# A change to a kernel

A Trainium2 kernel in raw Bass. Each change is traced through the code before it is run; then its result is given, and at the end why.

## The inputs

From the reference program:

~~~python
D_MODEL = 1024
BATCH = 1
SEQ = 1024
DEPTH = 2
DEC_BATCH = 8
DEC_SEQ = 16
PAST_LEN = 2048
CHUNK = 64
N_MIXERS = 2
N_HGRN_LAYERS = (DEPTH + 1) // 2
N_DSA_LAYERS = DEPTH // 2
EPS = 1e-6
HG_HEADS = 8
HG_KDIM = 128
HG_VDIM = D_MODEL // HG_HEADS
HG_FDIM = HG_HEADS * HG_KDIM
HG_IN = 2 * HG_FDIM + 2 * D_MODEL
REC_BLOCK = 32
N_HEADS = 16
HEAD_DIM = D_MODEL // N_HEADS
N_KV_HEADS = 4
N_GROUPS = N_HEADS // N_KV_HEADS
IDX_HEADS = 8
IDX_DIM = 64
TOPK_MAX = 256
Q_BLOCK = 64
ROPE_THETA = 500000.0
DSA_IN = N_HEADS * HEAD_DIM + 2 * N_KV_HEADS * HEAD_DIM + IDX_HEADS * IDX_DIM + IDX_DIM + IDX_HEADS
D_FF = 2816
CONV_W = 3
kernel_name = 'hybrid_hgrn2_dsa_stream_step'
F32 = jnp.float32
_drawn_inputs = setup_inputs
def setup_inputs(seed: int = 0) -> dict:
    key = jax.random.key(seed)
    ks = jax.random.split(key, 22)
    def nrm(k, shape, scale):
        return jax.random.normal(k, shape, F32) * scale
    return {
        'x_prompt': nrm(ks[0], (BATCH, SEQ, D_MODEL), 1.0),
        'x_sample': nrm(ks[1], (DEC_BATCH, DEC_SEQ, D_MODEL), 1.0),
        'cache_k': nrm(ks[2], (N_DSA_LAYERS, DEC_BATCH, PAST_LEN, N_KV_HEADS, HEAD_DIM), 1.0),
        'cache_v': nrm(ks[3], (N_DSA_LAYERS, DEC_BATCH, PAST_LEN, N_KV_HEADS, HEAD_DIM), 1.0),
        'cache_kidx': nrm(ks[4], (N_DSA_LAYERS, DEC_BATCH, PAST_LEN, IDX_DIM), 1.0),
        'state_hgrn': nrm(ks[5], (N_HGRN_LAYERS, DEC_BATCH, HG_HEADS, HG_KDIM, HG_VDIM), 0.5),
        'state_conv': nrm(ks[6], (DEPTH, DEC_BATCH, CONV_W - 1, D_FF), 1.0),
        'norm_mix': 1.0 + nrm(ks[7], (DEPTH, D_MODEL), 0.02),
        'norm_ffn': 1.0 + nrm(ks[8], (DEPTH, D_MODEL), 0.02),
        'norm_final': 1.0 + nrm(ks[9], (D_MODEL,), 0.02),
        'hg_w_in': nrm(ks[10], (N_HGRN_LAYERS, D_MODEL, HG_IN), D_MODEL ** -0.5),
        'hg_lb': nrm(ks[11], (N_HGRN_LAYERS + 1, HG_FDIM), 0.1),
        'hg_norm': 1.0 + nrm(ks[12], (N_HGRN_LAYERS, HG_VDIM), 0.02),
        'hg_w_out': nrm(ks[13], (N_HGRN_LAYERS, D_MODEL, D_MODEL), D_MODEL ** -0.5),
        'ds_w_in': nrm(ks[14], (N_DSA_LAYERS, D_MODEL, DSA_IN), D_MODEL ** -0.5),
        'ds_kln_w': 1.0 + nrm(ks[15], (N_DSA_LAYERS, IDX_DIM), 0.02),
        'ds_kln_b': nrm(ks[16], (N_DSA_LAYERS, IDX_DIM), 0.02),
        'ds_w_out': nrm(ks[17], (N_DSA_LAYERS, N_HEADS * HEAD_DIM, D_MODEL), (N_HEADS * HEAD_DIM) ** -0.5),
        'ffn_w_in': nrm(ks[18], (DEPTH, D_MODEL, 2 * D_FF), D_MODEL ** -0.5),
        'ffn_conv_w': nrm(ks[19], (DEPTH, CONV_W, D_FF), CONV_W ** -0.5),
        'ffn_conv_b': nrm(ks[20], (DEPTH, D_FF), 0.02),
        'ffn_w_down': nrm(ks[21], (DEPTH, D_FF, D_MODEL), D_FF ** -0.5),
    }
def setup_inputs(seed=0):
    import zlib
    import numpy as np
    out = dict(_drawn_inputs(seed))
    spreads = {}
    factors = {'norm_final': 23.023,
     'hg_norm': 10.926,
     'ds_kln_w': 26.891,
     'ffn_conv_b': 3.391,
     'norm_ffn': 2.706,
     'ds_kln_b': 21.051,
     'cache_k': 5.077,
     'cache_v': 3.984,
     'cache_kidx': 4.284,
     'ds_w_out': 3.069}
    for name, (base, spread) in spreads.items():
        noise = np.random.default_rng([zlib.crc32(name.encode()), seed]).standard_normal(out[name].shape)
        drawn = base * np.exp(spread * noise) if base else spread * noise
        out[name] = __import__('jax').numpy.asarray(drawn.astype(out[name].dtype))
    for name, factor in factors.items():
        out[name] = (out[name] * factor).astype(out[name].dtype)
    return out
~~~

## The kernel

This version passes the check below. Parts that the changes do not touch are left out, as marked.

~~~python
import functools
from contextlib import ExitStack
import numpy as np
import concourse.bass as bass
from concourse import mybir
ALU = mybir.AluOpType
ACT = mybir.ActivationFunctionType
AX = mybir.AxisListType
F32 = mybir.dt.float32
F32R = mybir.dt.float32r
BF16 = mybir.dt.bfloat16
I32 = mybir.dt.int32
P = 128
# ... lines 14 to 16 left out
T_PROMPT = 1024
# ... lines 18 to 21 left out
NT = T // P
PT = NT - 1
# ... lines 24 to 26 left out
PAST = 2048
HEADS = 8
CH = 64
# ... lines 30 to 48 left out
        self.nc, self.at, self.end = nc, at, end
    def take(self, name, shape, dtype=F32, at=None):
        size = int(np.prod(shape[1:])) * (2 if dtype == BF16 else 4)
        size = (size + 31) // 32 * 32
        if at is None:
            at = self.at
            self.at += size
            assert self.at <= self.end, (name, self.at - self.end)
        t = self.nc.alloc_sbuf_tensor_at(name, list(shape), dtype, offset=at)
        t_at[name] = at
        return t
t_at = {}
# ... lines 61 to 68 left out
        self.blocks, self.groups = env["norms"] * G * KB, env["norms"] * G
# ... lines 70 to 125 left out
        take = Space(nc, env["free"], env["end"]).take
        sem = env["late_sem"]
# ... lines 128 to 188 left out
class Slabs:
    def __init__(self, nc, sem, tag, weights, first, n, ring, raw, hi, lo, tick, ahead=None):
# ... lines 191 to 221 left out
    def block(self, pe, out, slot, h_hi, h_lo, g):
        for kb in range(KB):
            last = self.product(pe, out, slot, kb * P, h_hi[:, kb, g * GT:(g + 1) * GT], h_lo[:, kb, g * GT:(g + 1) * GT],
                                kb == 0, kb == KB - 1)
        return last
def pieces(n):
    return [(a, min(a + BANK, n)) for a in range(0, n, BANK)]
def spread(ap, shape):
    return ap.broadcast_to(shape)
def hgrn_phase(nc, env, x):
    io, const, sem, tick = env["io"], env["const"], env["sem"], env["tick"]
    sp_ = Space(nc, env["free"], env["end"])
    take = sp_.take
# ... lines 235 to 266 left out
    with ExitStack() as ctx:
        lin = [ctx.enter_context(nc.psum_tensor(f"hg_lin{g}", [P, BANK], F32)) for g in range(G)]
# ... lines 269 to 271 left out
        consts_in = sem("hg_consts_in")
# ... lines 273 to 276 left out
        turned, turned_out = sem("hg_turned"), sem("hg_turned_out")
# ... lines 278 to 575 left out
        def _(pe):
            tk = tick["pe"]
            ident = const["ident"]
# ... lines 579 to 581 left out
            def body(h, par0):
# ... lines 583 to 585 left out
                if has(h, 1, 9):
# ... lines 587 to 593 left out
                    for c in range(NC):
                        rows, col = c % 2 * CH, c // 2 * CH
# ... lines 596 to 679 left out
def ffn_phase(nc, env, x, layer):
    io, const, sem, tick = env["io"], env["const"], env["sem"], env["tick"]
    tag = f"ff{layer}"
    sp_ = Space(nc, env["free"], env["end"])
    def take(name, shape, dtype=F32, at=None):
        return sp_.take(tag + name, shape, dtype, None if at is None else t_at[tag + at])
# ... lines 686 to 692 left out
    W_EXT = CONV_W - 1
    SEQ_EXT = DEC_T + W_EXT
# ... lines 695 to 707 left out
    with ExitStack() as ctx:
        lin = [ctx.enter_context(nc.psum_tensor(f"{tag}lin{g}", [P, BANK], F32)) for g in range(2 * G)]
# ... lines 710 to 719 left out
        consts_in = sem(tag + "_consts_in")
# ... lines 721 to 837 left out
        def _(dve):
# ... lines 839 to 851 left out
            def gate_rows(c, j):
# ... lines 853 to 855 left out
                for g in range(G):
                    hold(dve, W.units, units_before(c) + 6 * j + g + 1, tk)
                    a, b = g * GT, min((g + 1) * GT, T_PROMPT)
                    last = dve.tensor_tensor(a_ext[:, j, W_EXT + a:W_EXT + b], lin[g][:, 0:b - a], std[:, g, 0:b - a], ALU.mult)
                    if g == G - 1:
                        last = dve.tensor_tensor(seqs(a_ext[:, j, W_EXT + T_PROMPT:], SEQ_EXT)[:, :, W_EXT:],
                                                 seqs(lin[g][:, b - a:GT], DEC_T), seqs(std[:, g, b - a:GT], DEC_T), ALU.mult)
                    last.then_inc(a_out, 1)
            def convolve(c, j):
# ... lines 865 to 869 left out
                for tap in range(CONV_W):
# ... lines 871 to 873 left out
                    if tap == 0:
                        b = conv_p[:, blk, CONV_W:CONV_W + 1]
                        dve.tensor_scalar(dst_p, src_p, w, b, ALU.mult, ALU.add)
                        last = dve.tensor_scalar(dst_s, src_s, w, b, ALU.mult, ALU.add)
                    else:
                        dve.drain()
                        dve.scalar_tensor_tensor(dst_p, src_p, w, dst_p, ALU.mult, ALU.add)
                        last = dve.scalar_tensor_tensor(dst_s, src_s, w, dst_s, ALU.mult, ALU.add)
# ... lines 882 to 960 left out
HEAD_D = 64
N_HEADS = 16
N_KV = 4
GROUP = N_HEADS // N_KV
QB = N_HEADS // 2
IDX_H = 8
# ... lines 967 to 972 left out
A_KEYS = PAST + T_SAMPLE
# ... lines 974 to 980 left out
def dsa_slabs(i):
# ... lines 982 to 988 left out
    cols = [w[:, o4:o5], w[:, o4:o5], wi, w[:, o3:o4], w[:, o1:o2], w[:, o2:o3], w[:, :o1][:, head_order()]]
# ... lines 990 to 999 left out
    half = ROT // 2
# ... lines 1001 to 1005 left out
    rows = np.arange(P)
# ... lines 1007 to 1024 left out
    take = sp_.take
# ... lines 1026 to 1038 left out
    sem = env["late_sem"]
# ... lines 1040 to 1052 left out
def project_index_phase(nc, env, x):
    io, const, sem, tick = env["io"], env["const"], env["sem"], env["tick"]
# ... lines 1055 to 1058 left out
    take = sp_.take
    h_hi, h_lo = take("pj_h_hi", [P, KB, T], F32R), take("pj_h_lo", [P, KB, T], F32R)
    w_hi, w_lo = take("pj_w_hi", [P, 2, SLAB], F32R), take("pj_w_lo", [P, 2, SLAB], F32R)
    rows = take("pj_rows", [P, 3, T])
# ... lines 1063 to 1070 left out
    with ExitStack() as ctx:
        lin = [ctx.enter_context(nc.psum_tensor(f"pj_lin{g}", [P, BANK], F32)) for g in range(G)]
        lnb = [ctx.enter_context(nc.psum_tensor(f"pj_ln{g}", [P, BANK], F32)) for g in range(G)]
        W = Slabs(nc, sem, "pj", io["weights"], HG_SLABS + FFN_SLABS, INDEX_PROJ, 2, raw, w_hi, w_lo, tick, ahead)
        N = Scaled(ahead, x, env["gains"][:, 2], h_hi, h_lo)
        consts_in, ki_out = sem("pj_consts_in"), sem("pj_ki_out")
# ... lines 1077 to 1096 left out
        def _(act):
# ... lines 1098 to 1106 left out
            for s in range(INDEX_PROJ):
# ... lines 1108 to 1115 left out
                for g in range(G):
                    act.wait_ge(W.units, 3 * s + g + 1)
                    act.activation(rows[:, BUF[s], g * GT:(g + 1) * GT], lin[g][:, 0:GT], ACT.Copy).then_inc(evac, 1)
# ... lines 1119 to 1126 left out
                elif s == 3:
                    for g in range(G):
                        act.wait_ge(rt_turned, g + 1)
                        turned = lnb[g][:, 0:GT].rearrange("p (t c) -> p t c", c=P)[:, :, 0:IDX_H]
                        act.activation(rt[:, 0, 3 * g:3 * g + 3, :], turned, ACT.Copy)
                        act.activation(rt[:, 1, 3 * g:3 * g + 3, :], turned, ACT.Copy, scale=WI_SCALE).then_inc(rt_read, 1)
# ... lines 1133 to 1141 left out
        def _(dve):
# ... lines 1143 to 1154 left out
            dve.wait_ge(consts_in, 48)
# ... lines 1156 to 1159 left out
            for g in range(G):
                cols = slice(g * GT, (g + 1) * GT)
# ... lines 1162 to 1192 left out
                        i = pe.transpose(lnb[g][:, tile * P:(tile + 1) * P], src(g, tile), const["ident"][:, :])
# ... lines 1194 to 1216 left out
def project_attention_phase(nc, env, x):
    io, const, sem, tick = env["io"], env["const"], env["sem"], env["tick"]
    k_sb, v_sb, cos, sin, rt = env["k"], env["v"], env["cos"], env["sin"], env["rt"]
# ... lines 1220 to 1230 left out
    rows, swapped, roped = spare.take("pb_rows", [P, 2, T]), spare.take("pb_swapped", [P, T]), spare.take("pb_roped", [P, 2, T])
# ... lines 1232 to 1240 left out
    with ExitStack() as ctx:
        lin = [ctx.enter_context(nc.psum_tensor(f"pb_lin{n}", [P, BANK], F32)) for n in range(2 * G)]
# ... lines 1243 to 1254 left out
        def _(pool):
# ... lines 1256 to 1260 left out
            pool.dma_start(io["v_out"], v_sb[:, :, :]).then_inc(kv_out, 16)
# ... lines 1262 to 1265 left out
            for par in range(2):
                pool.wait_ge(q_out[par], 16 * QB // 2)
# ... lines 1268 to 1310 left out
        def _(dve):
# ... lines 1312 to 1326 left out
            scores = [score_p[:, score_at(t):score_at(t + 1)] for t in tiles]
            masks = [mask_p[:, mask_at(t):mask_at(t + 1)] for t in tiles]
            steps = list(range(IN_SELECT, BITS))
            parts = [(m, part) for m in range(2) for part in range(Search.PARTS)]
            def search_on():
# ... lines 1332 to 1334 left out
                for n in range(2):
                    if parts:
                        m, part = parts.pop(0)
# ... lines 1338 to 1378 left out
                                         rows[:, s % 2, (3 * g + tile) * P:(3 * g + tile + 1) * P], const["ident"][:, :])
# ... lines 1380 to 1414 left out
class Search:
    def __init__(self, take, tag="se"):
# ... lines 1417 to 1425 left out
    def tally(self, dve, scores, junk, m, one_row=False):
        at, score = m * scores[0].shape[1], scores[m]
        c = 0 if one_row else m
        dve.tensor_scalar(junk[:, at:at + score.shape[1]], score, self.cand[:, c:c + 1].bitcast(F32), 0.0, ALU.is_ge, ALU.add,
                          accum_out=self.count[:, m:m + 1])
# ... lines 1431 to 1439 left out
        for cols, bound, few in self.too_few(n):
# ... lines 1441 to 1460 left out
    PARTS = 4
# ... lines 1462 to 1479 left out
class SignSearch(Search):
# ... lines 1481 to 1485 left out
    def signs(self, act, score, junk, m):
        return act.activation(junk[:, 0:score.shape[1]], score, ACT.Sign, bias=self.cand[:, m:m + 1].bitcast(F32), scale=-1.0,
                              accum_out=self.count[:, m:m + 1])
# ... lines 1489 to 1506 left out
def select_phase(nc, env, x):
    io, sem, tick = env["io"], env["sem"], env["tick"]
# ... lines 1509 to 1514 left out
    take = sp_.take
# ... lines 1516 to 1520 left out
    keys = [take("se_keys0", [P, PAST])]
# ... lines 1522 to 1536 left out
    NCHK = len(chunks)
    units = [(b, c) for b in range(DEC_B) for c in range(NCHK)]
    with ExitStack() as ctx:
        bank = [ctx.enter_context(nc.psum_tensor(f"se_bank{n}", [P, BANK], F32)) for n in range(8)]
# ... lines 1541 to 1543 left out
        consts_in = sem("se_consts_in")
# ... lines 1545 to 1552 left out
        def _(sp):
            for dst, src in ((same_t[:, :], io["same_t"]), (own_b[:, :], io["own_b"]), (other[:, :], io["other"])):
                sp.dma_start(dst, src).then_inc(consts_in, 16)
            clear_spent(sp, env)
            for b in range(DEC_B):
# ... lines 1558 to 1561 left out
                sp.dma_start(keys[b % 2][:, :], io["cache_ki"][b]).then_inc(keys_in[b % 2], 16)
# ... lines 1563 to 1571 left out
        def _(pe):
            pe.wait_ge(w_rows_set, 1)
            pe.wait_ge(consts_in, 48)
# ... lines 1575 to 1577 left out
            for t in tiles:
                for h in range(IDX_H):
# ... lines 1580 to 1584 left out
                    cols = slice(t * P - Q0, (t + 1) * P - Q0)
# ... lines 1586 to 1616 left out
        def _(act):
            act.activation(ki_hi[:, :], ki[:, 0:T_PROMPT], ACT.Copy).then_inc(hi_set, 1)
            for n in range(IDX_B):
                act.activation(qi_hi[:, n], qi[:, n, Q0:T_PROMPT], ACT.Copy).then_inc(hi_set, 1)
# ... lines 1621 to 1643 left out
        def _(dve):
            dve.wait_ge(consts_in, 48)
# ... lines 1646 to 1671 left out
            for t in tiles:
                keys_n = (t + 1) * P
                score = score_p[:, score_at(t):score_at(t + 1)]
                for h in range(IDX_H):
# ... lines 1676 to 1680 left out
                    else:
                        dve.scalar_tensor_tensor(score, relu_p[:, n % 2, 0:keys_n], w, score, ALU.mult, ALU.add).then_inc(p_added, 1)
# ... lines 1683 to 1698 left out
                    decided += 1
            assert decided == SE_SIGNS
def attend_prompt_phase(nc, env, x):
    io, const, sem, tick = env["io"], env["const"], env["sem"], env["tick"]
    k_sb, v_sb, mask_p = env["k"], env["v"], env["mask_p"]
    mask_s, o_t, search, tail, other = env["mask_s"], env["o_t"], env["search"], env["tail"], env["other"]
    score_p, score_s = env["score_p"], env["score_s"]
    search_s, search_p = env["search_s"], env["search_p"]
    take = Space(nc, env["scores_end"], env["end"]).take
    ties_p = env["ties_p"]
    spent = Space(nc, t_at["score_p"] + 4 * score_at(SEARCHED[0][-1] + 1), t_at["score_s"]).take
# ... lines 1710 to 1720 stand in the diff
    sel_half = idle("ap_sel_half", [2 * GROUP, P])
# ... lines 1722 to 1733 stand in the diff
        qk_done, maxed, exped, turned, turned_out, pv_done = (
# ... lines 1735 to 1741 stand in the diff
            sp.dma_start(sel_half[:, :], io["sel_half"]).then_inc(consts_in, 16)
            sp.dma_start(own_head[:, :], io["own_head"]).then_inc(consts_in, 16)
            for t in range(PT):
# ... lines 1745 to 1753 stand in the diff
            pool.tensor_tensor(k_lo[:, :, 0:T_PROMPT], k_sb[:, :, 0:T_PROMPT], k_hi[:, :, :].bitcast(F32), ALU.subtract)
            for n, (t, j) in enumerate(blocks):
                pool.wait_ge(q_hi_set, n + 1)
# ... lines 1757 to 1820 stand in the diff
                act.wait_ge(o_set, u)
                act.activation(inv_of[:, :, :], ib[:, :].rearrange("p (j t) -> p j t", t=P), ACT.Copy).then_inc(inv_out, 1)
# ... lines 1823 to 1856 stand in the diff
                if part == 0:
                    search_s.above(dve, score_s[:, :], above, 0)
                elif part == 1:
                    search_s.settle(dve, score_s[:, :], above, 0)
                elif part < 2 + Search.PARTS:
                    search_s.finish_part(dve, score_s[:, :], mask_s[:, 0:S_KEYS], ties[:, :], 0, part - 2)
                else:
                    dve.tensor_copy(tail[:, :], mask_s[:, PAST:S_KEYS])
                    dve.drain()
                    dst = mask_s[:, PAST:A_KEYS].rearrange("p (b t) -> p b t", t=DEC_T)
                    dve.tensor_tensor(dst, spread(tail[:, :].unsqueeze(1), dst.shape), spread(other[:, :].unsqueeze(2), dst.shape),
                                      ALU.add)
            FINISH_PARTS = 3 + Search.PARTS
            def finish_prompt(m, part):
                t = SEARCHED[-1][m]
                score = score_p[:, score_at(t):score_at(t + 1)]
                if part == 0:
                    search_p.above(dve, score, above, m)
                elif part == 1:
                    search_p.settle(dve, score, above, m)
                else:
                    search_p.finish_part(dve, score, mask_p[:, mask_at(t):mask_at(t + 1)], ties_p[:, 0:score.shape[1]], m, part - 2)
            PROMPT_PARTS = [(m, part) for m in range(2) for part in range(2 + Search.PARTS)]
# ... lines 1880 to 1900 stand in the diff
            def spread_inv(u):
                dve.wait_ge(inv_turned, u + 1)
                dve.tensor_tensor(inv_rows[:, :, :], spread(ib[0:2 * GROUP, 0:P].unsqueeze(1), [2 * GROUP, GROUP, P]),
                                  spread(own_head[:, :].unsqueeze(2), [2 * GROUP, GROUP, P]), ALU.mult).then_inc(inv_rows_set, 1)
            def outputs(u):
                t, p = groups[u]
                dve.wait_ge(pv_done, u + 1)
# ... lines 1908 to 1923 stand in the diff
                    if at == SIGN_STEP - 1 and step < BITS - first_sample:
                        decide_samples(dve, env, first_sample + step)
                    part, at = divmod(u - 1, 2)
                    if at == 0 and 0 <= part < len(PROMPT_PARTS):
                        finish_prompt(*PROMPT_PARTS[part])
# ... lines 1929 to 1935 stand in the diff
    k_sb, v_sb, mask_s, o_t = env["k"], env["v"], env["mask_s"], env["o_t"]
    take = Space(nc, env["o_end"], env["end"]).take
    keys, vals = take("as_keys", [P, 2, PAST]), take("as_vals", [P, 2, PAST // P, N_KV * HEAD_D])
    probs, probs_t = take("as_probs", [P, 2, A_KEYS]), take("as_probs_t", [P, A_KEYS])
    q = take("as_q", [P, QB, T_SAMPLE])
    q_u = take("as_q_u", [P, 2, GROUP, DEC_T])
    rows_of = take("as_rows_of", [P, DEC_B, P], BF16)
    chunks = pieces(A_KEYS)
    NCHK = len(chunks)
    part_max, neg_max = take("as_part_max", [P, 2, NCHK]), take("as_neg_max", [P, 2, 1])
    total, inv = take("as_total", [P, 2, 1]), take("as_inv", [P, 2, 1])
    o = take("as_o", [P, P])
    tiles = [(a // P, e // P) for a, e in chunks]
    UNITS = 2 * DEC_B
    with ExitStack() as ctx:
        bank = [ctx.enter_context(nc.psum_tensor(f"as_bank{n}", [P, BANK], F32)) for n in range(8)]
        qk, tr, ob = bank[0:NCHK], bank[5:7], bank[7]
        consts_in = sem("as_consts_in")
        keys_in = [sem(f"as_keys_in{n}") for n in range(2)]
# ... lines 1955 to 1961 stand in the diff
            tk = tick["sp"]
            sp.dma_start(q[:, :, :], io["q_t"][:, :, T_PROMPT:T].rearrange("j p t -> p j t")).then_inc(consts_in, 16)
            sp.dma_start(rows_of[:, :, :], io["spread_b"]).then_inc(consts_in, 16)
            def load(b, par):
                for p in range(2):
                    if not isinstance(b, int):
                        hold(sp, qk_done, (b * 2 + (p - 1)) * NCHK, tk)
                    elif b:
                        sp.wait_ge(qk_done, (b * 2 + p - 1) * NCHK)
                    sp.dma_start(keys[:, p], io["cache_k"][b, p]).then_inc(keys_in[p], 16)
                if not (isinstance(b, int) and b < 2):
                    hold(sp, pv_done, b * 2 - 2, tk)
                sp.dma_start(vals[:, par], io["cache_v"][b]).then_inc(vals_in[par], 16)
            load(0, 0)
            load(1, 1)
# ... lines 1977 to 1982 stand in the diff
            def put_q(b):
                for p in range(2):
                    hold(pool, qk_done, (b * 2 + (p - 1)) * NCHK, tick["pool"])
                    pool.tensor_copy(q_u[:, p], q[:, GROUP * p:GROUP * (p + 1), :].rearrange("p g (b t) -> p g b t", t=DEC_T)[:, :, b, :])\
                        .then_inc(q_set, 1)
            put_q(0)
            with pool.Fori(1, DEC_B) as b:
                put_q(b)
        @block.tensor
        def _(pe):
            tk = tick["pe"]
            pe.wait_ge(consts_in, 32)
            def scores(u, b, p, vals_no, c):
                a, e = chunks[c]
                if c == 0:
                    hold(pe, q_set, u + 1, tk)
                    hold(pe, keys_in[p], (b + 1) * 16, tk)
                hold(pe, read, (u - 1) * NCHK + c + 1, tk)
                out = qk[c]
                pe.matmul(out[:, 0:e - a], rows_of[:, b, :], mask_s[:, a:e], start=True, stop=False)
                for half in range(2):
                    rows = slice(half * HEAD_D, (half + 1) * HEAD_D)
                    rhs = keys[rows, p, a:e] if c < NCHK - 1 else k_sb[rows, p, T_PROMPT:T]
                    i = pe.matmul(out[rows, 0:e - a], q_u[rows, p].rearrange("p g t -> p (g t)"), rhs, start=False, stop=True)
                i.then_inc(qk_done, 1)
            def turn(u, p, c):
                if c == 0:
                    hold(pe, exped, u + 1, tk)
                hold(pe, turned_out, u * NCHK + c - 1, tk)
                lo, hi = tiles[c]
                for n in range(lo, hi):
                    i = pe.transpose(tr[(c + p * NCHK) % 2][:, (n - lo) * P:(n - lo + 1) * P], probs[:, p, n * P:(n + 1) * P], const["ident"][:, :])
                i.then_inc(turned, 1)
            def values(u, b, p, par, vals_no):
                hold(pe, turned_out, (u + 1) * NCHK, tk)
                if p == 0:
                    hold(pe, vals_in[par], (vals_no + 1) * 16, tk)
                hold(pe, o_copied, u, tk)
                n = PAST // P
                for c in range(n + 1):
                    rhs = vals[:, par, c, p * P:(p + 1) * P] if c < n else v_sb[:, NT - 1, p * P:(p + 1) * P]
                    i = pe.matmul(ob[:, 0:P], probs_t[:, c * P:(c + 1) * P], rhs, start=c == 0, stop=c == n)
                i.then_inc(pv_done, 1)
            def turn_o(u):
                hold(pe, o_out, u + 1, tk)
                pe.transpose(ob[:, P:2 * P], o[:, :], const["ident"][:, :]).then_inc(o_turned, 1)
            def body(b, par, vals_no, first=False):
                for p in range(2):
                    u = b * 2 + p
                    for c in range(NCHK):
                        scores(u, b, p, vals_no, c)
                        if not (first and p == 0):
                            turn(u - 1, 1 - p, c)
                    if not (first and p == 0):
                        if p == 0:
                            values(u - 1, b - 1, 1, 1 - par, None)
# ... lines 2039 to 2051 left out
        def _(act):
            tk = tick["act"]
            def softmax(u, p):
                hold(act, maxed, u + 1, tk)
                act.activation(probs[:, p], probs[:, p], ACT.Exp, bias=neg_max[:, p], accum_out=total[:, p]).then_inc(exped, 1)
            def copy(u, p, c):
# ... lines 2058 to 2061 left out
                act.activation(probs_t[:, a:e], tr[(c + p * NCHK) % 2][:, 0:e - a], ACT.Copy).then_inc(turned_out, 1)
# ... lines 2063 to 2075 left out
        def _(dve):
            tk = tick["dve"]
            def maxima(u, p):
                for c, (a, e) in enumerate(chunks):
                    hold(dve, qk_done, u * NCHK + c + 1, tk)
                    if c == 0:
                        hold(dve, turned, (u - 1) * NCHK, tk)
                    dve.tensor_scalar(probs[:, p, a:e], qk[c][:, 0:e - a], 0.0, None, ALU.add, ALU.max,
                                      accum_out=part_max[:, p, c:c + 1]).then_inc(read, 1)
                dve.drain()
                dve.reduce_max(neg_max[:, p], part_max[:, p, :], AX.X)
                dve.drain()
                dve.tensor_scalar(neg_max[:, p], neg_max[:, p], -1.0, None, ALU.mult).then_inc(maxed, 1)
            def outputs(u, b, p):
                hold(dve, exped, u + 1, tk)
                dve.reciprocal(inv[:, p], total[:, p])
                hold(dve, pv_done, u + 1, tk)
                hold(dve, o_turned, u, tk)
                dve.drain()
                dve.tensor_scalar(o[:, :], ob[:, 0:P], inv[:, p], None, ALU.mult).then_inc(o_out, 1)
                hold(dve, o_turned, u + 1, tk)
                for half in range(2):
                    rows = slice(half * HEAD_D, (half + 1) * HEAD_D)
                    dst = o_t[rows, GROUP * p:GROUP * (p + 1), T_PROMPT:T].rearrange("p g (b t) -> p g b t", t=DEC_T)[:, :, b, :]
                    src = ob[rows, P + half * HEAD_D:P + (half + 1) * HEAD_D].rearrange("p (g t) -> p g t", t=DEC_T)
                    i = dve.tensor_copy(dst, src)
                i.then_inc(o_copied, 1)
# ... lines 2103 to 2112 left out
def attend_out_phase(nc, env, x):
    io, sem, tick, o_t = env["io"], env["sem"], env["tick"], env["o_t"]
    take = Space(nc, env["o_end"], env["end"]).take
# ... lines 2116 to 2120 left out
    with ExitStack() as ctx:
        lin = [ctx.enter_context(nc.psum_tensor(f"ao_lin{g}", [P, BANK], F32)) for g in range(G)]
# ... lines 2123 to 2139 left out
        def _(act):
# ... lines 2141 to 2144 left out
            for g in range(G):
                cols = slice(g * GT, (g + 1) * GT)
                act.activation(o_hi[:, :, cols], o_t[:, :, cols], ACT.Copy).then_inc(hi_set, 1)
# ... lines 2148 to 2156 left out
        def _(dve):
            for g in range(G):
                dve.wait_ge(hi_set, g + 1)
                cols = slice(g * GT, (g + 1) * GT)
                dve.tensor_tensor(o_lo[:, :, cols], o_t[:, :, cols], o_hi[:, :, cols].bitcast(F32), ALU.subtract).then_inc(lo_set, 1)
                if g == 0:
                    W.split_lo(dve, 0, 0, 0)
            for s in range(KB):
                if s + 1 < KB:
                    W.split_lo(dve, s + 1, (s + 1) % 2, (s + 1) % 2)
                for g in range(G):
                    dve.wait_ge(W.units, 3 * s + g + 1)
                    xs = x[:, s, g * GT:(g + 1) * GT]
                    dve.tensor_tensor(xs, xs, lin[g][:, 0:GT], ALU.add).then_inc(added, 1)
# ... lines 2171 to 2181 left out
def final_phase(nc, env, x):
    io, const, sem, tick = env["io"], env["const"], env["sem"], env["tick"]
    take = Space(nc, env["free"], env["end"]).take
# ... lines 2185 to 2187 left out
    PARTS = 2
    with ExitStack() as ctx:
        bank = [ctx.enter_context(nc.psum_tensor(f"fn_bank{g}", [P, BANK], F32)) for g in range(G)]
# ... lines 2191 to 2279 left out
def load_x(sp, io, x, x_in, g):
    cols = slice(g * GT, (g + 1) * GT)
    sp.dma_start(x[:, :, cols], io["x"][:, :, cols]).then_inc(x_in[g], 16)
def program(nc, io):
    io["q_t"] = nc.dram_tensor("q_t", (QB, P, T), F32, kind="Internal").ap()
    io["x_keep"] = nc.dram_tensor("x_keep", (P, KB, T), F32, kind="Internal").ap()
    with ExitStack() as ctx:
        sem = lambda name: ctx.enter_context(nc.semaphore(name))
        early = [ctx.enter_context(ExitStack()) for n in range(EARLY)]
        spent = [[] for n in range(EARLY)]
        def early_sem(n, name):
            spent[n].append(early[n].enter_context(nc.semaphore(name)))
# ... lines 2292 to 2295 left out
        ctx.enter_context(nc.sbuf_tensor("arena", [P, (end - free) // 4 - 16], F32))
        sp_ = Space(nc, free, end)
        x = sp_.take("x", [P, KB, T])
        const = {n: sp_.take("c_" + n, [P, P]) for n in ("ident", "ones", "ones_v")}
        gains = sp_.take("c_gains", [P, 5, KB])
        env = {"io": io, "const": const, "sem": sem, "tick": tick, "free": sp_.at, "end": end, "gains": gains,
# ... lines 2302 to 2306 left out
        consts_in = sem("consts_in")
        with nc.Block() as block:
            @block.sync
            def _(sp):
                load_x(sp, io, x, env["x_in"], 0)
                for n in const:
                    sp.dma_start(const[n][:, :], io[n]).then_inc(consts_in, 16)
                sp.dma_start(gains[:, :, :], io["gains"].rearrange("n p k -> p n k")).then_inc(consts_in, 16)
                sp.wait_ge(consts_in, 16 * (len(const) + 1))
        env["spent"] = spent
        for n, phase in enumerate(PHASES):
            env["sem"], env["phase"] = functools.partial(early_sem, n) if n < EARLY else sem, n
# ... lines 2319 to 2332 left out
    io = {name: nc.dram_tensor("in_" + name, a.shape, mybir.dt.from_np(a.dtype), kind="ExternalInput").ap()
          for name, a in arrays.items()}
    for name, shape in OUTS.items():
        io[name] = nc.dram_tensor("out_" + name, shape, F32, kind="ExternalOutput").ap()
# ... lines 2337 to 2348 left out
~~~

## The check

Each version is built for the chip and then run in the instruction-level simulator with its race detector on. The run must end, and the outputs must be finite and agree with the reference within bounds. A version can fail by a data race, a semaphore race, a deadlock, NaN or inf, wrong values, a read of memory that it has not written, or a refusal by the build. The simulator fills memory that was never written with NaN and refuses most reads of bytes that still belong to an earlier tile. The race detector takes semaphore waits and drains, with what follows from them, as order. Queue order serves between TensorE's matmuls and transposes, except in the row-tile case below; on another engine it does not order a compute instruction's write after an earlier compute instruction's read, whatever the distance. It also counts as data races, when nothing orders them, two engines on one PSUM bank and 32-partition quadrant, reads included; two matmuls from different row tiles of one tiling mode into one bank and quadrant; and two Pool instructions in which different Q7 cores both read or both write the same 16 partitions, the cores being counted from each operand's start partition. A wait on an engine's compute instruction covers its earlier compute instructions. Most reads of SBUF or PSUM bytes last written under another tensor's name are refused, padding included.

## Change 1, to the kernel above

~~~diff
--- before.py
+++ after.py
@@ -1710,11 +1710,12 @@
     above = spent("ap_above", [P, S_KEYS])
     ties = spent("ap_ties", [P, S_KEYS], BF16)
     COLS = GROUP * P
-    probs, probs_t = take("ap_probs", [P, 2, 2, T_PROMPT]), take("ap_probs_t", [P, PT, 2, COLS])
+    probs, probs_t = take("ap_probs", [P, 2, 2, T_PROMPT]), take("ap_probs_t0", [P, PT, 2, COLS])
+    probs_t = probs_t, take("ap_probs_t1", [P, PT, 2, COLS], at=t_at["x"])
     q, q_hi, q_lo = take("ap_q", [P, 2, QB, P]), take("ap_q_hi", [P, QB, P], F32R), take("ap_q_lo", [P, QB, P], F32R)
     k_hi = take("ap_k_hi", [P, 2, T_PROMPT], F32R)
     k_lo = take("ap_k_lo", [P, 2, T], F32R, at=t_at["at_k"])
-    part_max, neg_max = take("ap_part_max", [P, 2, 2]), take("ap_neg_max", [P, 2, 2, 1])
+    part_max, neg_max = take("ap_part_max", [P, 2, 2, 2]), take("ap_neg_max", [P, 2, 2, 1])
     total, inv = take("ap_total", [P, 2, 2 * GROUP]), take("ap_inv", [P, 2, 2 * GROUP])
     idle = Space(nc, t_at["at_ki"], t_at["at_wi"]).take
     inv_rows, inv_of = idle("ap_inv_rows", [2 * GROUP, GROUP, P]), idle("ap_inv_of", [P, GROUP, P])
@@ -1722,12 +1723,26 @@
     own_head = take("ap_own_head", [2 * GROUP, GROUP])
     blocks = [(t, j) for t in range(PT) for j in range(QB)]
     groups = [(t, p) for t in range(PT) for p in range(2)]
-    LAG, AHEAD = 2, QB - 2
+    LAG, TAIL, AHEAD = 2, GROUP, QB - 2
+    score_pieces, turn_pieces = [], []
+    for t, j in blocks:
+        at = sum(len(p) for p in score_pieces)
+        score_pieces.append([(at + c, a, e) for c, (a, e) in enumerate(pieces((t + 1) * P))])
+        for half in range(2):
+            at = sum(len(p) for p in turn_pieces)
+            turn_pieces.append([(at + c, a, e) for c, (a, e) in enumerate(pieces((t + 1) * P))])
+    def scores_up_to(n):
+        return score_pieces[n][-1][0] + 1
+    def turns_up_to(n, half, c=-1):
+        return turn_pieces[2 * n + half][c][0] + 1
+    def value_parts(t, part):
+        return [c for c in range(t + 1) if max(0, c - 1) == part]
     SIGN_STEP, first_sample = 3, env["sample_steps"]
     settled = SIGN_STEP * (BITS - first_sample)
     with ExitStack() as ctx:
         bank = [ctx.enter_context(nc.psum_tensor(f"ap_bank{n}", [P, BANK], F32)) for n in range(8)]
         qk, tr, ob, ib = (bank[0:2], bank[2:4]), bank[4:6], bank[6], bank[7]
+        qk_read = sem("ap_qk_read")
         q_in = [sem(f"ap_q_in{n}") for n in range(2)]
         consts_in = sem("ap_consts_in")
         k_hi_set, q_hi_set, q_lo_set = sem("ap_k_hi_set"), sem("ap_q_hi_set"), sem("ap_q_lo_set")
@@ -1735,7 +1750,6 @@
             sem("ap_" + n) for n in ("qk_done", "maxed", "exped", "turned", "turned_out", "pv_done"))
         inv_set, inv_turned, inv_rows_set, inv_done, inv_out, o_set = (
             sem("ap_" + n) for n in ("inv_set", "inv_turned", "inv_rows_set", "inv_done", "inv_out", "o_set"))
-        x_back = sem("ap_x_back")
         block = ctx.enter_context(nc.Block())
         @block.sync
         def _(sp):
@@ -1745,9 +1759,6 @@
                 if t >= 2:
                     sp.wait_ge(q_lo_set, QB * (t - 1))
                 sp.dma_start(q[:, t % 2], io["q_t"][:, :, t * P:(t + 1) * P].rearrange("j p t -> p j t")).then_inc(q_in[t % 2], 16)
-                if t == 1:
-                    sp.dma_start(x[:, :, :], io["x_keep"]).then_inc(x_back, 16)
-            sp.wait_ge(x_back, 16)
         @block.gpsimd
         def _(pool):
             pool.wait_ge(k_hi_set, 1)
@@ -1757,64 +1768,73 @@
                 pool.tensor_tensor(q_lo[:, j], q[:, t % 2, j], q_hi[:, j].bitcast(F32), ALU.subtract).then_inc(q_lo_set, 1)
         @block.tensor
         def _(pe):
-            def scores(n, half):
+            def scores(n, c):
                 t, j = blocks[n]
-                rows = slice(half * HEAD_D, (half + 1) * HEAD_D)
+                k, a, e = score_pieces[n][c]
                 pe.wait_ge(q_lo_set, n + 1)
-                if n:
-                    pe.wait_ge(maxed, 2 * n + half - 1)
-                for c, (a, e) in enumerate(pieces((t + 1) * P)):
-                    out, keys = qk[half][c][:, 0:e - a], (rows, j // GROUP, slice(a, e))
-                    pe.matmul(out, q_hi[rows, j, :], k_hi[keys], start=True, stop=False)
-                    pe.matmul(out, q_lo[rows, j, :], k_hi[keys], start=False, stop=False)
-                    i = pe.matmul(out, q_hi[rows, j, :], k_lo[keys], start=False, stop=True)
+                if k >= 2:
+                    pe.wait_ge(qk_read, 2 * (k - 1))
+                outs = [qk[half][k % 2][:, 0:e - a] for half in range(2)]
+                rows = [slice(half * HEAD_D, (half + 1) * HEAD_D) for half in range(2)]
+                keys = (j // GROUP, slice(a, e))
+                for half in range(2):
+                    pe.matmul(outs[half], q_hi[rows[half], j, :], k_hi[(rows[half], *keys)], start=True, stop=False)
+                for half in range(2):
+                    pe.matmul(outs[half], q_lo[rows[half], j, :], k_hi[(rows[half], *keys)], start=False, stop=False)
+                for half in range(2):
+                    i = pe.matmul(outs[half], q_hi[rows[half], j, :], k_lo[(rows[half], *keys)], start=False, stop=True)
                 i.then_inc(qk_done, 1)
             def turn(n, half):
-                t, j = blocks[n]
                 pe.wait_ge(exped, 2 * n + half + 1)
-                if n or half:
-                    pe.wait_ge(turned_out, 2 * n + half)
-                for c in range(t + 1):
-                    i = pe.transpose(tr[c // 4][:, c % 4 * P:(c % 4 + 1) * P], probs[:, n % 2, half, c * P:(c + 1) * P],
-                                     const["ident"][:, :])
-                i.then_inc(turned, 1)
-            def values(u):
-                t, p = groups[u]
-                if u == 0:
-                    pe.wait_ge(consts_in, 32)
+                for k, a, e in turn_pieces[2 * n + half]:
+                    if k >= 2:
+                        pe.wait_ge(turned_out, k - 1)
+                    for c in range(a // P, e // P):
+                        i = pe.transpose(tr[k % 2][:, c * P - a:(c + 1) * P - a], probs[:, n % 2, half, c * P:(c + 1) * P],
+                                         const["ident"][:, :])
+                    i.then_inc(turned, 1)
+            def turn_inv(u):
                 pe.wait_ge(inv_set, u + 1)
                 pe.wait_ge(inv_out, u)
                 pe.transpose(ib[0:2 * GROUP, 0:P], inv[:, u % 2], const["ident"][:, :]).then_inc(inv_turned, 1)
-                pe.wait_ge(turned_out, 2 * GROUP * (u + 1))
-                pe.wait_ge(o_set, u)
-                for c in range(t + 1):
+            def values(u, part):
+                t, p = groups[u]
+                if part == 0:
+                    pe.wait_ge(turned_out, turns_up_to(GROUP * u + GROUP - 1, 1))
+                    pe.wait_ge(o_set, u)
+                for c in value_parts(t, part):
                     for half in range(2):
                         col = (p * 2 + half) * HEAD_D
-                        i = pe.matmul(ob[half * HEAD_D:(half + 1) * HEAD_D, :], v_sb[:, c, col:col + HEAD_D], probs_t[:, c, half, :],
-                                      start=c == 0, stop=c == t)
-                i.then_inc(pv_done, 1)
+                        i = pe.matmul(ob[half * HEAD_D:(half + 1) * HEAD_D, :], v_sb[:, c, col:col + HEAD_D],
+                                      probs_t[u % 2][:, c, half, :], start=c == 0, stop=c == t)
+                    if c == t:
+                        i.then_inc(pv_done, 1)
             def spread_sums(u):
+                if u == 0:
+                    pe.wait_ge(consts_in, 32)
                 pe.wait_ge(inv_rows_set, u + 1)
                 pe.matmul(ib[:, :], sel_half[:, :], inv_rows[:, :, :].rearrange("r j t -> r (j t)"), start=True, stop=True)\
                     .then_inc(inv_done, 1)
-            for n in range(len(blocks) + LAG + 2):
+            for n in range(len(blocks) + LAG + TAIL):
                 m = n - LAG
                 for half in range(2):
-                    if n < len(blocks):
-                        scores(n, half)
                     if 0 <= m < len(blocks):
                         turn(m, half)
-                if m > 0 and m % GROUP == 0:
-                    spread_sums(m // GROUP - 1)
-                if 0 <= m < len(blocks) and m % GROUP == GROUP - 1:
-                    values(m // GROUP)
+                    if half == 0 and m >= GROUP and m % GROUP == 0:
+                        turn_inv(m // GROUP - 1)
+                    if half == 1 and m > GROUP and m % GROUP == 1:
+                        spread_sums(m // GROUP - 1)
+                    if n < len(blocks) and half < len(score_pieces[n]):
+                        scores(n, half)
+                    if m >= GROUP:
+                        values(m // GROUP - 1, 2 * (m % GROUP) + half)
         @block.scalar
         def _(act):
             def split_q(n):
                 t, j = blocks[n]
                 act.wait_ge(q_in[t % 2], 16 * (t // 2 + 1))
                 if t:
-                    act.wait_ge(qk_done, 2 * (n - QB + 1))
+                    act.wait_ge(qk_done, scores_up_to(n - QB))
                 act.activation(q_hi[:, j], q[:, t % 2, j], ACT.Copy).then_inc(q_hi_set, 1)
             def copy_inv(u):
                 act.wait_ge(inv_done, u + 1)
@@ -1823,34 +1843,35 @@
             act.activation(k_hi[:, :, :], k_sb[:, :, 0:T_PROMPT], ACT.Copy).then_inc(k_hi_set, 1)
             for n in range(QB):
                 split_q(n)
-            for n in range(len(blocks) + LAG):
-                m = n - LAG
-                if m > GROUP and m % GROUP == 1:
-                    copy_inv(m // GROUP - 1)
+            for n in range(len(blocks) + LAG + TAIL):
+                m, e = n - LAG, n - 1
                 for half in range(2):
-                    if m >= 0:
+                    if 0 <= m < len(blocks):
                         t, j = blocks[m]
-                        act.wait_ge(turned, 2 * m + half + 1)
-                        act.wait_ge(pv_done, m // GROUP)
+                        u = m // GROUP
+                        if u >= 2:
+                            act.wait_ge(pv_done, u - 1)
                         cols = slice(j % GROUP * P, (j % GROUP + 1) * P)
-                        for c, (a, e) in enumerate(pieces((t + 1) * P)):
-                            i = act.activation(probs_t[:, a // P:e // P, half, cols], tr[c][:, 0:e - a].rearrange("p (c t) -> p c t", t=P), ACT.Copy)
-                        i.then_inc(turned_out, 1)
-                    if n < len(blocks):
-                        t, j = blocks[n]
-                        keys, u = (t + 1) * P, n // GROUP
-                        act.wait_ge(maxed, 2 * n + half + 1)
+                        for k, a, b in turn_pieces[2 * m + half]:
+                            act.wait_ge(turned, k + 1)
+                            act.activation(probs_t[u % 2][:, a // P:b // P, half, cols], tr[k % 2][:, 0:b - a].rearrange("p (c t) -> p c t", t=P),
+                                           ACT.Copy).then_inc(turned_out, 1)
+                    if half == 0 and m > GROUP and m % GROUP == 2:
+                        copy_inv(m // GROUP - 1)
+                    if 0 <= e < len(blocks):
+                        t, j = blocks[e]
+                        keys, u = (t + 1) * P, e // GROUP
+                        act.wait_ge(maxed, 2 * e + half + 1)
                         if u > 1:
                             act.wait_ge(inv_set, u - 1)
                         r = half * GROUP + j % GROUP
-                        act.activation(probs[:, n % 2, half, 0:keys], probs[:, n % 2, half, 0:keys], ACT.Exp, bias=neg_max[:, n % 2, half],
+                        act.activation(probs[:, e % 2, half, 0:keys], probs[:, e % 2, half, 0:keys], ACT.Exp, bias=neg_max[:, e % 2, half],
                                        accum_out=total[:, u % 2, r:r + 1]).then_inc(exped, 1)
                     step, at = divmod(2 * n + half, SIGN_STEP)
                     if at == 0 and step < BITS - first_sample:
                         sign_samples(act, env, first_sample + step)
                 if QB <= n + AHEAD < len(blocks):
                     split_q(n + AHEAD)
-            copy_inv(len(groups) - 1)
         @block.vector
         def _(dve):
             def finish_samples(part):
@@ -1880,21 +1901,24 @@
             finish_at = settled + 2 * len(PROMPT_PARTS) + 2
             assert finish_at + 2 * FINISH_PARTS <= 2 * blocks.index((SEARCHED[-1][0], 0))
             dve.wait_ge(consts_in, 32)
-            def maxima(n, half):
+            def maxima(n, c):
                 t, j = blocks[n]
-                dve.wait_ge(qk_done, 2 * n + half + 1)
-                if n >= 2:
-                    dve.wait_ge(turned, 2 * (n - 2) + half + 1)
-                parts = pieces((t + 1) * P)
-                for c, (a, e) in enumerate(parts):
-                    dve.tensor_tensor_reduce(out=probs[:, n % 2, half, a:e], in0=qk[half][c][:, 0:e - a],
+                k, a, e = score_pieces[n][c]
+                last = c == len(score_pieces[n]) - 1
+                dve.wait_ge(qk_done, k + 1)
+                for half in range(2):
+                    if n >= 2:
+                        dve.wait_ge(turned, turns_up_to(n - 2, half, min(c, len(score_pieces[n - 2]) - 1)))
+                    dve.tensor_tensor_reduce(out=probs[:, n % 2, half, a:e], in0=qk[half][k % 2][:, 0:e - a],
                                              in1=mask_p[:, mask_at(t) + a:mask_at(t) + e], scale=1.0, scalar=-3e38,
-                                             op0=ALU.add, op1=ALU.max, accum_out=part_max[:, half, c:c + 1])
-                dve.drain()
-                if len(parts) == 2:
-                    dve.tensor_tensor(part_max[:, half, 0:1], part_max[:, half, 0:1], part_max[:, half, 1:2], ALU.max)
-                    dve.drain()
-                dve.tensor_scalar(neg_max[:, n % 2, half], part_max[:, half, 0:1], -1.0, None, ALU.mult).then_inc(maxed, 1)
+                                             op0=ALU.add, op1=ALU.max, accum_out=part_max[:, n % 2, half, c:c + 1]).then_inc(qk_read, 1)
+                    if last:
+                        dve.drain()
+                    if last and c == 1:
+                        dve.tensor_tensor(part_max[:, n % 2, half, 0:1], part_max[:, n % 2, half, 0:1], part_max[:, n % 2, half, 1:2], ALU.max)
+                        dve.drain()
+                    if last:
+                        dve.tensor_scalar(neg_max[:, n % 2, half], part_max[:, n % 2, half, 0:1], -1.0, None, ALU.mult).then_inc(maxed, 1)
             def invert(u):
                 dve.wait_ge(exped, 2 * GROUP * (u + 1))
                 dve.reciprocal(inv[:, u % 2], total[:, u % 2]).then_inc(inv_set, 1)
@@ -1908,16 +1932,16 @@
                 dve.wait_ge(inv_out, u + 1)
                 dve.tensor_tensor(o_t[:, GROUP * p:GROUP * (p + 1), t * P:(t + 1) * P], ob[:, :].rearrange("p (j t) -> p j t", t=P),
                                   inv_of[:, :, :], ALU.mult).then_inc(o_set, 1)
-            for n in range(len(blocks) + LAG + 2):
+            for n in range(len(blocks) + LAG + TAIL):
                 m = n - LAG
                 for half in range(2):
-                    if n < len(blocks):
+                    if n < len(blocks) and half < len(score_pieces[n]):
                         maxima(n, half)
-                    if half == 0 and n and n % GROUP == 0 and n <= len(blocks):
+                    if half == 0 and n > GROUP and n % GROUP == 1 and n // GROUP <= len(groups):
                         invert(n // GROUP - 1)
-                    if half == 0 and m > 0 and m % GROUP == 0:
+                    if half == 1 and m >= GROUP and m % GROUP == 0:
                         spread_inv(m // GROUP - 1)
-                    if half == 1 and m > GROUP and m % GROUP == 1 and m < len(blocks):
+                    if half == 0 and m > GROUP and m % GROUP == GROUP - 1:
                         outputs(m // GROUP - 1)
                     u = 2 * n + half
                     step, at = divmod(u, SIGN_STEP)
@@ -1929,7 +1953,6 @@
                     part, at = divmod(u - finish_at, 2)
                     if at == 0 and 0 <= part < FINISH_PARTS:
                         finish_samples(part)
-            outputs(len(groups) - 1)
             dve.drain()
 def attend_sample_phase(nc, env, x):
     io, const, sem, tick = env["io"], env["const"], env["sem"], env["tick"]
@@ -1955,7 +1978,7 @@
         vals_in = [sem(f"as_vals_in{n}") for n in range(2)]
         q_set, qk_done, read, exped, turned, turned_out, pv_done, o_out, o_turned, o_copied = (
             sem("as_" + n) for n in ("q_set", "qk_done", "read", "exped", "turned", "turned_out", "pv_done", "o_out", "o_turned", "o_copied"))
-        maxed = sem("as_maxed")
+        maxed, x_back = sem("as_maxed"), sem("as_x_back")
         block = ctx.enter_context(nc.Block())
         @block.sync
         def _(sp):
@@ -1977,6 +2000,8 @@
             with sp.Fori(1, DEC_B // 2) as m:
                 load(m * 2, 0)
                 load(m * 2 + 1, 1)
+            sp.dma_start(x[:, :, :], io["x_keep"]).then_inc(x_back, 16)
+            sp.wait_ge(x_back, 16)
         @block.gpsimd
         def _(pool):
             pool.wait_ge(consts_in, 32)
~~~

### Trace

1. Hunks in order.
- Second buffer `ap_probs_t1` [P, PT, 2, COLS] placed at `t_at["x"]`; `part_max` gains a block-parity axis.
- `TAIL`, piece tables `score_pieces`/`turn_pieces` (global counter k), `value_parts`; new semaphore `qk_read`.
- `x_back` and the reload of `x` leave the prompt phase.
- PE: `scores` per piece with both halves interleaved in `qk[half][k % 2]`; `turn` per piece in `tr[k % 2]`; `turn_inv` split off; `values` in 8 parts; new loop order.
- ACT: copies per piece into `probs_t[u % 2]`, Exp one block later, `copy_inv` at m%4==2.
- DVE: `maxima` per piece; `invert`, `spread_inv`, `outputs` moved.
- Sample phase: `x_back` and the reload of `x` at the end.

2. Constants: T=1152, PT=8, GROUP=4, BANK=512; 64 blocks, 16 groups, n=0..69, m=n-2. Blocks 0..31 have one piece (k=n); from block 32, k=32+2(n-32)+c. Turn pieces: k=2m+half below block 32, then 64+4(m-32)+2half+c.

3. Does `probs_t1` fit in `x`, and who names the bytes? It needs 8·2·512·4=32768 bytes; `x` holds 8·1152·4=36864. `values` reads `probs_t[u % 2][:, c, half, :]` for c≤t, all written under that name by the four blocks of group u, waited by `turns_up_to(GROUP * u + GROUP - 1, 1)`. The printed prompt and sample lines never read `x`. The whole of `x` is rewritten by the moved DMA, waited by `sp.wait_ge(x_back, 16)`, before `attend_out_phase` reads it. The save into `x_keep` is left out.

4. Score banks. Piece k writes `qk[half][k % 2]` after `qk_read >= 2 * (k - 1)`: both DVE reads of pieces 0..k-2 (k=2: 2; k=34: 66). The two halves are row tiles 0:64 and 64:128 and go to banks {0,1} and {2,3}, so no bank is shared across row tiles. `qk_done` rides on the last matmul; the Trainium skill, "TensorE: Matmul & The Clock Gate", states that matmuls complete in program order. DVE waits `qk_done >= k + 1`. The slot reuse is closed by these two waits.

5. Does the write of `probs[:, n % 2, half, a:e]` follow the transposes of block n-2? n=34, c=0, half 0: `turns_up_to(32, 0, 0)`=65, covering columns 0:512; c=1 waits 66. n=32, c=1: min(1,0)=0, and block 30 never used columns past 512. Those transposes wait `exped`, so the Exp of n-2 and its read of `neg_max` are covered too. `part_max` is reread after `dve.drain()`, and block n-1's drains stand before the rewrite at block n.

6. Transpose banks. Piece k waits `turned_out >= k - 1`, the copy of piece k-2 in the same `tr[k % 2]`; ACT waits `turned >= k + 1`. ACT's write into `probs_t[u % 2]` waits `pv_done >= u - 1`, the values of group u-2. `value_parts(0, 0)`=[0]; t=7 gives part 0=[0,1], parts 1..6=[2]..[7], so every c is covered and `pv_done` counts once per group, 16 in all. `ob` has `start=c == 0` per half in separate quadrants, and `o_set >= u` precedes part 0.

7. Progress. PE at (n, half): `turn(n-2, half)` needs Exp of block n-2, issued by ACT at n-1, needing `maxed` from DVE at n-2, needing PE scores at n-2. For two pieces both `maxed` increments come at DVE (n,1), still in order 2n+1, 2n+2. For group u: `invert` at n=4u+5 (Exp of block 4u+3 at ACT n=4u+4), `turn_inv` at n=4u+6 half 0, `spread_inv` n=4u+6 half 1, `spread_sums` n=4u+7, `copy_inv` n=4u+8, `outputs` n=4u+9, last `values` part n=4u+9 half 1 at the latest. Does `outputs(u)` at DVE (4u+9, 0) wait on a PE step that needs a later DVE step? `pv_done` for t=7 comes at part 6 = (4u+9, 0), past the last `scores`; where `scores` is issued, it waits `qk_read` for piece k-2, from DVE n-1 or earlier. No cycle. u=15 ends at n=69, inside the range; all 16 groups are emitted. `split_q` at n+6 waits scores of block n-2. The sign and decide helpers are left out.

8. Bank 7 (`ib`). `turn_inv(u)` waits `inv_out >= u`, `spread_inv` waits `inv_turned`, `spread_sums` waits `inv_rows_set`, `copy_inv` waits `inv_done` and `o_set >= u`. The chain is complete; `inv_rows` is rewritten only after `inv_turned(u+1)`, which follows `inv_out(u)`.

9. `inv[:, u % 2]`: does `invert(u)` follow the PE read in `turn_inv(u-2)`? DVE issues `spread_inv(u-2)` at n=4u-2 with `wait_ge(inv_turned, u - 1)`, before n=4u+5. Closed. `total[:, u % 2]` is rewritten after `inv_set >= u - 1`.

10. Removed wait `pe.wait_ge(maxed, ...)`: it guarded `qk`, now guarded by `qk_read`. `q_lo[:, j]` is rewritten after `q_hi_set`, which follows `qk_done >= scores_up_to(n - QB)`; `q` reload waits `q_lo_set`. `k_hi` reaches PE through `q_lo_set` behind `k_hi_set`. `k_lo` has no increment, but the wait on the later Pool instruction covers it.

11. Does `mask_p` get finished before use? `maxima` and `finish_prompt` keep their DVE step index u=2n+half. `maxima(n, 0)` now reads the mask for both halves at (n,0); the first read is still at (n,0), and the assert puts `finish_at + 2 * FINISH_PARTS` before the last searched tiles, with drains from each intervening block. From block 32 the (n,0) step holds no drain, so finish parts there sit beside fewer drains. `finish_prompt` parts run at odd u, that is (n,1) after `maxima`, one per block. With one piece the drains come at (n,0), with two at (n,1) before the part: a drain always separates consecutive parts. Does that hold for `finish_samples`? `finish_at` = 3·steps+26, parity set by left-out constants. Parts are two steps apart, and each block holds a drain between any two same-half steps: at (n,0) parts, `maxima(n,1)` or `maxima(n+1,0)` drains between. Closed. For `decide_samples`, three steps apart, at least one `last` piece lies between. A part at (n,0) followed by a decide at (n,1) of a one-piece block lacks the former drain, but decides end at `settled`, before `finish_at`. A prompt part and a decide can share a step, decide first, and touch `search_p` versus the sample search; those bodies are left out.

12. New semaphore use. `then_inc(qk_read, 1)` on `tensor_tensor_reduce` with `accum_out` matches the sample phase's increment on an accumulating `tensor_scalar`; one PSUM input only. The total is 192; each new semaphore has a single incrementer. Net one semaphore is added; the overall count cannot be formed. SBUF does not grow: `part_max` goes 16 to 32 bytes, both padded to 32.

13. Weighing. No race, cycle or stale read appears in the printed lines. The riskiest new access is the ACT write into `ap_probs_t1` over `x` and its reuse, closed by `act.wait_ge(pv_done, u - 1)` and the moved reload with `sp.wait_ge(x_back, 16)`. The residual risk lies in unseen search helpers, unseen uses of `x` and the semaphore budget. The forecast is a pass.

Verdict before the run: it passes the check (chance of passing: 66 in 100).

### Result

The version passed the check. It also gave the right result on a Trainium2 chip.

## Why change 1 passed

A near version failed with a data race:

~~~text
RaceCondition: Single-core race (core 0)
WRITE(ap_part_max_13285) without proper synchronization with prior op READ(ap_part_max_13285) which is DVE instruction #2374, but this WRITE is only synchronized with DVE instructions through #2373.
Prior Instruction I-16963 : DVE TensorScalarPtr out=[dt.float32@ap_neg_max_13286_set+1:[[4, 128], [1, 1]]] in=[dt.float32@ap_part_max_13285_set+2:[[4, 128], [1, 1]], -1] op0=AluOpType.mult reverse0=False op1=AluOpType.bypass reverse1=False apply_transpose=False is_tensor_scalar_addr=False is_scalar_tensor_tensor=False is_tensor_tensor_scan=False negate_second_output=False  update:S[ap_maxed]++1
[cut]
~~~

From that version to this one:

~~~diff
--- before.py
+++ after.py
@@ -1716,5 +1716,5 @@
     k_hi = take("ap_k_hi", [P, 2, T_PROMPT], F32R)
     k_lo = take("ap_k_lo", [P, 2, T], F32R, at=t_at["at_k"])
-    part_max, neg_max = take("ap_part_max", [P, 2, 2]), take("ap_neg_max", [P, 2, 2, 1])
+    part_max, neg_max = take("ap_part_max", [P, 2, 2, 2]), take("ap_neg_max", [P, 2, 2, 1])
     total, inv = take("ap_total", [P, 2, 2 * GROUP]), take("ap_inv", [P, 2, 2 * GROUP])
     idle = Space(nc, t_at["at_ki"], t_at["at_wi"]).take
@@ -1912,12 +1912,12 @@
                     dve.tensor_tensor_reduce(out=probs[:, n % 2, half, a:e], in0=qk[half][k % 2][:, 0:e - a],
                                              in1=mask_p[:, mask_at(t) + a:mask_at(t) + e], scale=1.0, scalar=-3e38,
-                                             op0=ALU.add, op1=ALU.max, accum_out=part_max[:, half, c:c + 1]).then_inc(qk_read, 1)
+                                             op0=ALU.add, op1=ALU.max, accum_out=part_max[:, n % 2, half, c:c + 1]).then_inc(qk_read, 1)
                     if last:
                         dve.drain()
                     if last and c == 1:
-                        dve.tensor_tensor(part_max[:, half, 0:1], part_max[:, half, 0:1], part_max[:, half, 1:2], ALU.max)
+                        dve.tensor_tensor(part_max[:, n % 2, half, 0:1], part_max[:, n % 2, half, 0:1], part_max[:, n % 2, half, 1:2], ALU.max)
                         dve.drain()
                     if last:
-                        dve.tensor_scalar(neg_max[:, n % 2, half], part_max[:, half, 0:1], -1.0, None, ALU.mult).then_inc(maxed, 1)
+                        dve.tensor_scalar(neg_max[:, n % 2, half], part_max[:, n % 2, half, 0:1], -1.0, None, ALU.mult).then_inc(maxed, 1)
             def invert(u):
                 dve.wait_ge(exped, 2 * GROUP * (u + 1))
~~~

The weak place is `part_max` in `maxima`. The change puts both halves in one call and drains only `if last`, so from block 32 the c=0 call holds no drain.

In the near version the half-1 `tensor_scalar` into `neg_max` read `part_max[:, half, 0:1]`. The next block's c=0 `tensor_tensor_reduce` then rewrote those bytes through `accum_out`, with no drain between and no wait reaching that block's `maxed`. The message agrees: I-16963 reads `ap_part_max_13285_set+2` (half 1, column 0) and writes `ap_neg_max_13286_set+1` (even block, half 1). The write is ordered only through #2373, the point of the preceding drain. The pair is an even block from 32 on and the block after it; the message does not say which. Half 0 escapes because half 1's drain follows its read.

The deciding rule is the check's: outside TensorE, queue order does not order a compute instruction's write after an earlier compute instruction's read. The Trainium skill, "VectorE: DVE Perf Modes", measures a same-engine read-after-write, not this write after a read, and no chip run of the near version is shown.

The index `part_max[:, n % 2, half, c:c + 1]` moves the rewrite to block n+2. That lies behind block n+1's drains and behind `dve.wait_ge(turned, ...)`, which follows `exped` and `maxed` of block n. In the earlier kernel every `maxima(n, half)` drained, so the other half's drain lay between.

The trace in hindsight. Step 5 decided it: "block n-1's drains stand before the rewrite at block n" holds through the parity axis, which it does not name. Step 13 ranked `ap_probs_t1` riskiest instead.

Step 11 is false in "each block holds a drain between any two same-half steps": between (31,0) and (32,0) `maxima` drains nowhere, since block 31 has no second piece and c=0 of block 32 is not last.

Steps 3, 7, 11 and 12 rested on left-out lines: the `x_keep` save, the search helpers and the semaphore count. The pass settles those doubts.

To carry over. When a raw Bass change makes a `dve.drain()` conditional or reorders a DVE loop, list each small scratch such as an `accum_out` target, and find the drain or wait between its last read and its next write, above all on trips where the piece count changes.
